# A change to a kernel

A Trainium2 kernel in Tile. Each change is traced through the code before it is run; then its result is given, and at the end why.

## The inputs

From the reference program:

~~~python
D_MODEL = 1024
BATCH = 1
SEQ = 512
DEPTH = 2
GRID_W = 64
CTX_LEN = 256
N_MIXERS = 2
N_CONV_LAYERS = (DEPTH + N_MIXERS - 1) // N_MIXERS
N_ATTN_LAYERS = DEPTH // N_MIXERS
HEAD_DIM = 128
N_HEADS = D_MODEL // HEAD_DIM
N_KV_HEADS = N_HEADS // 4
GQA_GROUP = N_HEADS // N_KV_HEADS
QKV_DIM = (N_HEADS + 2 * N_KV_HEADS) * HEAD_DIM
ROPE_THETA = 10000.0
ROPE_FREQS = HEAD_DIM // 4
Q_BLOCK = 128
D_FF = 2816
CONV_WIDTH = 3
N_SUBLAYERS = 3
N_MOD = 3
NORM_EPS = 1e-6
MACARON_WEIGHT = 0.5
kernel_name = "hybrid_conv_gqa_macaron_dit"
_drawn_inputs = setup_inputs
def setup_inputs(seed: int = 0) -> dict:
    key = jax.random.key(seed)
    ks = jax.random.split(key, 20)
    d, f = D_MODEL, D_FF
    nrm = jax.random.normal
    return {
        "x": nrm(ks[0], (BATCH, SEQ, d), jnp.float32),
        "c": nrm(ks[1], (BATCH, d), jnp.float32),
        "ctx": nrm(ks[2], (BATCH, CTX_LEN, d), jnp.float32),
        "c_ctx": nrm(ks[3], (d,), jnp.float32),
        "ada_w": nrm(ks[4], (DEPTH, d, N_SUBLAYERS * N_MOD * d), jnp.float32) * (0.5 * d ** -0.5),
        "ada_b": nrm(ks[5], (DEPTH, N_SUBLAYERS * N_MOD * d), jnp.float32) * 0.02,
        "norm_g": 1.0 + 0.02 * nrm(ks[6], (DEPTH, N_SUBLAYERS, d), jnp.float32),
        "final_g": 1.0 + 0.02 * nrm(ks[7], (d,), jnp.float32),
        "ffn_w_in": nrm(ks[8], (DEPTH, 2, d, 2 * f), jnp.float32) * d ** -0.5,
        "ffn_w_out": nrm(ks[9], (DEPTH, 2, f, d), jnp.float32) * f ** -0.5,
        "conv_w_in": nrm(ks[10], (N_CONV_LAYERS, d, 3 * d), jnp.float32) * d ** -0.5,
        "conv_w": nrm(ks[11], (N_CONV_LAYERS, CONV_WIDTH, d), jnp.float32) * CONV_WIDTH ** -0.5,
        "conv_w_out": nrm(ks[12], (N_CONV_LAYERS, d, d), jnp.float32) * d ** -0.5,
        "attn_w_qkv": nrm(ks[13], (N_ATTN_LAYERS, d, QKV_DIM), jnp.float32) * d ** -0.5,
        "attn_q_g": 1.0 + 0.02 * nrm(ks[14], (N_ATTN_LAYERS, HEAD_DIM), jnp.float32),
        "attn_k_g": 1.0 + 0.02 * nrm(ks[15], (N_ATTN_LAYERS, HEAD_DIM), jnp.float32),
        "attn_w_o": nrm(ks[16], (N_ATTN_LAYERS, N_HEADS * HEAD_DIM, d), jnp.float32) * (N_HEADS * HEAD_DIM) ** -0.5,
    }
def setup_inputs(seed=0):
    import zlib
    import numpy as np
    out = dict(_drawn_inputs(seed))
    spreads = {}
    factors = {'ctx': 5.278, 'norm_g': 4.064, 'final_g': 2.861, 'attn_q_g': 8.0, 'attn_k_g': 8.0}
    for name, (base, spread) in spreads.items():
        noise = np.random.default_rng([zlib.crc32(name.encode()), seed]).standard_normal(out[name].shape)
        drawn = base * np.exp(spread * noise) if base else spread * noise
        out[name] = __import__('jax').numpy.asarray(drawn.astype(out[name].dtype))
    for name, factor in factors.items():
        out[name] = (out[name] * factor).astype(out[name].dtype)
    return out
~~~

## The kernel

This version passes the check below. Parts that the changes do not touch are left out, as marked.

~~~python
import numpy as np
from contextlib import ExitStack, contextmanager
from types import SimpleNamespace
import concourse.bass as bass
import concourse.tile as tile
from concourse import mybir
from concourse._compat import with_exitstack
from concourse.masks import make_identity
F32 = mybir.dt.float32
F32R = mybir.dt.float32r
BF16 = mybir.dt.bfloat16
AF = mybir.ActivationFunctionType
ALU = mybir.AluOpType
AX = mybir.AxisListType
PSUM = bass.MemoryType.PSUM
P = 128
D = 1024
KC = D // P
F = 2816
FC = F // P
NL = 512
NX = 256
NT = NL + NX
NH = NT // 2
HEADS = 8
KVH = 2
HD = 128
EPS = 1e-6
GRID_W = 64
# ... lines 30 to 36 stand in the diff
LAT, CTX = 0, 1
BOTH = ((0, NL), (NL, NX))
HALVES = ((0, NL // 2), (NL // 2, NL // 2))
TOKENS = ((0, NH), (NH, NH))
ORDERED = {mybir.EngineType.PE, mybir.EngineType.SP}
CHAIN_ORDERED = {mybir.EngineType.DVE}
BOOT_ORDERED = {mybir.EngineType.DVE, mybir.EngineType.Activation}
VECTORS = (("cvec", 2 * KC), ("ada_b", 18 * KC), ("norm_g", 6 * KC), ("final_g", KC), ("conv_w", 3 * KC), ("attn_q_g", 2), ("attn_k_g", 2))
LN_EXP = "natural_log_exp_and_others"
RAWS = 5
GD_TAGS = ("g1", "g2", "c22")
GRANULES = 8
AHEAD = 3
WO_EARLY = 2
PRODUCTS = {"M1": ("A11", "B11", "A"), "M2": ("A12", "B21", "B"), "M3": ("S4", "B22", "C"), "M4": ("A22", "T4", "A"),
            "M5": ("S1", "T1", "C"), "M6": ("S2", "T2", "A"), "M7": ("S3", "T3", "A")}
T_SLOTS = {"B11": (0, 1), "B21": (2, 3), "B12": (4, 5), "T4": (4, 5), "T1": (6, 7), "B22": (8, 9), "T2": (10, 11), "T3": (12, 13)}
F_SLOTS = {(0, 0): 12, (1, 0): 13, (0, 1): 10, (1, 1): 11}
HELD_AFTER_T = ((6, 7), (10, 11), (8, 9))
LAST_T_SLOTS = {"B11": (0, 1), "B21": (2, 3), "B12": (6, 7), "T4": (6, 7), "T1": (8, 13), "B22": (9, 10), "T2": (11, 12), "T3": (4, 5)}
LAST_F_SLOTS = {(0, 0): 4, (1, 0): 5, (0, 1): 11, (1, 1): 12}
HELD_AFTER_LAST_T = ((8, 13), (11, 12), (9, 10))
HELD_AFTER_HEADS = ((6, 7), (9, 10))
def segments(off, n):
    out = []
    if off < NL:
        out.append((LAT, off, min(off + n, NL) - off))
    if off + n > NL:
        out.append((CTX, max(off, NL), off + n - max(off, NL)))
    return out
def product_order(count, parts, direct, boot=False):
    ends = {}
    at = 0
    for pi, n in enumerate(parts):
        at += n
        ends[at - 1] = pi
    order = []
    def done(c):
        if c in ends:
            order.append((ends[c], "out"))
    if boot:
        order += [(c, half + k) for half, k in ("00", "01", "10") for c in range(direct)]
        order += [(c, "11") for c in range(direct)]
    else:
        order += [(c, h + k) for h in "01" for c in range(2) for k in "01"]
        for c in range(2, direct):
            order += [(c, "10"), (c, "00"), (c, "11"), (c, "01")]
    order += [(direct, m) for m in ("M1", "M2")]
    for c in range(direct):
        done(c)
    order += [(direct, m) for m in ("M5", "M6")]
    for c in range(direct + 1, count):
        order += [(c, "M1"), (c, "M2"), (c - 1, "M7"), (c, "M5"), (c, "M6"), (c - 1, "M4")]
        if c == count - 1:
            order.append((c, "M7"))
        order.append((c - 1, "M3"))
        done(c - 1)
    order += [(count - 1, "M4"), (count - 1, "M3")]
    done(count - 1)
    return order
@with_exitstack
def backbone(ctx: ExitStack, tc: tile.TileContext, a: dict, out: bass.AP):
# ... lines 99 to 101 left out
    xp = ctx.enter_context(tc.tile_pool(name="xp", bufs=1))
    tmp = ctx.enter_context(tc.tile_pool(name="tmp", bufs=4))
    wp = ctx.enter_context(tc.tile_pool(name="wp", bufs=3))
# ... lines 105 to 108 left out
    def psum(**tags):
        with ExitStack() as st:
            for tag, n in tags.items():
# ... lines 112 to 120 left out
    vec, at = {}, 0
# ... lines 122 to 142 left out
    bias = ctile("bias", [P, BOOT_DIRECT, 2, 2])
    def slot(n, shape, name, dt=F32R):
# ... lines 145 to 165 left out
                t = wp.tile([P, D], F32, name=f"raw{n}", tag="raw", bufs=RAWS)[:, : u * k * P]
# ... lines 167 to 189 left out
    def place(n, where, k):
# ... lines 191 to 194 left out
        elif where[0] == "home":
            return [t[:, : k * P].rearrange("p (k c) -> p k c", c=P) for t in homes[where[1]]()]
        else:
            key, pair, j = where
            if key + str(pair) not in held_tiles:
                held_tiles[key + str(pair)] = [slot(s, [3, D // 2], f"{key}{s}") for s in pair]
            return [t[:, j, : k * P].rearrange("p (k c) -> p k c", c=P) for t in held_tiles[key + str(pair)]]
        return [t[:, z, : k * P].rearrange("p (k c) -> p k c", c=P) for z in range(2)]
    def w_fill(most=1 << 30):
        end = state["next"] + most
        while state["next"] < min(len(stream), end):
# ... lines 206 to 240 left out
    def add_plain(raw, u, ks, where=None, event=None, pinned=False):
# ... lines 242 to 251 left out
    def add_out(w, k0, npart, held=None, key="", events=(None, None), home=lambda m: None, pinned=lambda m: False):
        for m in range(0, KC, 2):
            n = raw_add(w[:, m : m + 2, k0 : k0 + npart, :], (2, npart), 2)
            for u in range(2):
                mm = m + u
                if held and mm // 3 < len(held):
                    add_plain(n, u, slice(0, npart), (key, held[mm // 3], mm % 3), events[mm // 3], pinned(mm))
                else:
                    add_plain(n, u, slice(0, npart), home(mm), None, pinned(mm))
    def add_products(key, sources, order, parts, direct, out_w, held, home=lambda c, kh: None, between=None):
        raw = {}
        seen = set()
        def need(c, which):
            if (c, which) not in raw:
                raw[c, which] = raw_add(sources[c][which], (1, KC), 2 if c < direct else 1)
        for c, which in ((0, 0), (0, 1), (1, 0), (1, 1)):
            need(c, which)
        for c, m in order:
            if m == "out":
                last = c == len(parts) - 1
                outs = out_w(c)
                add_out(*outs, held=held if last else None, key=f"{key}held", events=((key, "M5"), (key, "M6"), (key, "M3")))
                continue
            for which in range(2):
                need(c, which)
            if (c, m) == (0, "10") and between:
                between()
            if c >= direct:
                add_product(raw[c, 0], raw[c, 1], m)
            elif (c, m[1]) not in seen:
                seen.add((c, m[1]))
                k0 = 4 * int(m[1])
                for which in range(2):
                    where = home(c, int(m[1]))
                    add_plain(raw[c, which], 0, slice(k0, k0 + 4), where and ("home", (*where, which)))
    def add_product(g, u, m):
        def quad(q):
            return raw_tiles[g if q < 2 else u][0][:, 0, slice(4 * (q % 2), 4 * (q % 2) + 4)]
        def sub(o, x, y):
            dve.tensor_tensor(out=quad(o), in0=quad(x), in1=quad(y), op=ALU.subtract)
        def make(dh, dl):
            if m == "M1":
                split(dh, dl, quad(0))
            elif m == "M2":
                split(dh, dl, quad(1))
            elif m == "M5":
                sub(0, 0, 2)
                dve.tensor_tensor(out=quad(2), in0=quad(2), in1=quad(3), op=ALU.add)
                split(dh, dl, quad(2))
            elif m == "M6":
                sub(2, 3, 0)
                split(dh, dl, quad(2))
            elif m == "M7":
                split(dh, dl, quad(0))
            elif m == "M4":
                split(dh, dl, quad(3))
            else:
                sub(1, 1, 2)
                split(dh, dl, quad(1))
# ... lines 311 to 317 stand in the diff
        conv_pairs += [((j, 0), (j, 1)), ((j + 1, 0), (j + 1, 1)), ((j, 2), (j + 1, 2))]
    def starts(parts):
        out = [0]
        for n in parts:
            out.append(out[-1] + n)
        return out
    boot_raws = {}
# ... lines 325 to 335 stand in the diff
        ffn_products(0, 0, lambda c, kh: ("late", c) if kh and c < 2 else None, gate_raws)
        sources = [[a["conv_w_in"][j][:, u] for j, u in pair] for pair in conv_pairs]
        add_products("c01", sources, conv_order, (6, 6), CONV_DIRECT, lambda p: (a["conv_w_out"], 4 * p, 4), HELD_AFTER_T)
        ffn_products(0, 2)
        ffn_products(1, 0)
        add_units(a["attn_w_qkv"][0], lambda u, k0: ("slot", 12 + u, 4) if k0 else None, ("f10", "M7"))
        for t in range(1, 5):
            add_units(a["attn_w_qkv"][t])
        n = [raw_add(a["attn_w_qkv"][5][:, u : u + 1], (1, KC), 2) for u in range(2)]
        for q in range(4):
            add_plain(n[q // 2], 0, slice(4 * (q % 2), 4 * (q % 2) + 4))
        early = range(4, 4 + WO_EARLY)
        add_out(a["attn_w_o"], 0, 4, home=lambda m: ("home", ("wo", m - 4)) if m in early else None, pinned=lambda m: m >= 2)
        add_out(a["attn_w_o"], 4, 4, HELD_AFTER_HEADS, "oheld", ("head5", "head7"), pinned=lambda m: m < 6)
        ffn_products(1, 2)
    w_list()
    silu_c = ctile("silu_c", [P, KC, 2])
    ada_tasks = []
    ada_done = set()
    boot_tiles = {}
    def ada_setup(bp):
        act.activation(silu_c, cvec, AF.Sigmoid)
        dve.tensor_mul(silu_c, silu_c, cvec)
        wide = boot_tiles["silu"] = bp.tile([P, KC, 32], F32, name="silu_p", tag="silu_p")
        dve.memset(wide, 0.0)
        dve.tensor_copy(wide[:, :, :2], silu_c)
        ident = boot_tiles["ident"] = bp.tile([P, P], F32, name="identb", tag="identb")
        make_identity(nc, ident)
        boot_tiles["sums"] = bp.tile([P, 4, 2], F32, name="ads", tag="ads")
    def ada_put(i, hm, src_ps, vs):
        ks = slice(4 * (hm % 2), 4 * (hm % 2) + 4)
        to = slice(vs.start, vs.stop)
        bias = ada_b[:, i, hm // 2, ks].unsqueeze(2).to_broadcast((P, 4, len(vs)))
        dve.tensor_tensor(out=mods[i][:, hm // 2, ks, to], in0=src_ps[:, :, to], in1=bias, op=ALU.add)
    def ada_load(i, hm, places):
# ... lines 371 to 377 left out
    def ada_direct(i, hm, loaded, tag, turned="S"):
# ... lines 379 to 392 left out
        sums = boot_tiles["sums"]
        dve.tensor_reduce(out=sums, in_=pt.rearrange("p j (g c) -> p j c g", g=4)[:, :, :2, :], axis=AX.X, op=ALU.add)
        ada_put(i, hm, sums, range(2))
# ... lines 396 to 423 left out
    def ada_list():
        tasks = [(i, hm) for i in range(2) for hm in range(18) if i or hm > 5]
        at = 0
        for key, end in ADA_BY.items():
            steps = []
            for kh in range(2):
                steps += [lambda kh=kh: silu_load(kh)] + [rest] * 3
                for t in range(at, end):
# ... lines 432 to 436 left out
            at = end
    def bg_start(key, pool, order, direct, total):
        first, last = 10 if key == "c01" else 12, 7 * (total - 2 - direct) - 1
        n = room = 0
        for c, m in order:
            if m == "out":
                room += KC * OUT_SHARE * (first <= n < last)
            elif c >= direct:
                n += 1
                room += first <= n <= last
        pace.update(n=0, done=0, first=first, room=room, used=0, steps=sum(t < ADA_BY.get(key, 30) for t, _ in ada_tasks))
        ahead.update(pool=pool, depth={"c01": 2, "f00": 4}.get(key, 5), limit=KC * ADA_BY.get(key, 30), start=ahead.get("limit", 0))
# ... lines 449 to 583 left out
    def opening(i, s):
        rs = {}
        def rstd(grp, parts):
            rs[grp] = norm_rstd(grp, *parts)
# ... lines 588 to 627 left out
        def sums(which, p):
            if which == "T1":
                minus(full[0, 0], full[0, 1], full[0, 0], p)
            elif which == "T2":
                minus(full[0, 0], full[1, 1], full[0, 0], p)
            elif which == "T3":
                if p == 0:
                    full["T3"] = gp.tile([P, 4, geo.half], F32, name="fT3", tag="G1")
                minus(full["T3"], full[1, 1], full[0, 1], p)
            else:
                if p == 0:
                    full["T4"] = gp.tile([P, 4, geo.half], F32, name="fT4", tag="G3")
                minus(full["T4"], full[1, 0], full[0, 0], p)
        def sum_parted(which, p):
# ... lines 642 to 651 left out
        def parts(tok):
            rs["parts", tok] = norm_parts(geo.tokens[tok])
        def root(tok):
            rstd(geo.tokens[tok], rs["parts", tok])
        def root_sum(tok):
            rs["sum", tok] = root_of(*rs["parts", tok], geo.tokens[tok][1])
# ... lines 658 to 666 left out
        return dict(rs=rs, evict=evict, start=start, early=early, shift_columns=shift_columns, squares=squares, square=square, square_sum=square_sum, fill=w_fill, parts=parts, root=root, root_sum=root_sum, root_rest=root_rest, normed=normed, modulated=modulated, parted=parted, sums=sums, sum_parted=sum_parted)
    def mm3(ps, wh, wl, xh, xl, first, last, **kw):
        pe.matmul(ps, wh, xh, start=first, stop=False, **kw)
        pe.matmul(ps, wh, xl, start=False, stop=False, **kw)
        pe.matmul(ps, wl, xh, start=False, stop=last, **kw)
# ... lines 672 to 688 left out
    def project(grp, units, ps, interleave=False, mid=None, hooks={}):
        off, n = grp
        up = list(zip(units, ps))
        order = [(k, q) for k in range(KC) for q in up] if interleave else [(k, q) for q in up for k in range(KC)]
        for q, (k, (unit, p)) in enumerate(order):
            hook = hooks.get(q, mid if 2 * q == len(order) else None)
# ... lines 695 to 705 left out
    def out_steps(groups, passes, gh, gl, npart, after, alloc, width, scarce=0):
# ... lines 707 to 721 left out
        held = []
        major = width == 3
        for m0 in range(0, KC, width):
            ms = range(m0, min(m0 + width, KC))
            units = [w_ahead(scarce) if scarce else w_get() for _ in ms]
            if after:
                run(passes[0], ms, units, major)
                held.append((ms, units))
                for m in ms:
                    sq_add(m, passes[0])
# ... lines 732 to 743 left out
        if after:
            in_order()
            steps = iter(after(passes[0], norm_parts(passes[0])))
            flat = [(m, u) for ms, units in held for m, u in zip(ms, units)]
            n2 = 1 if width == 3 else 2
            behind = PASS_STEPS[n2]
            for j in range(0, KC, n2):
                ms, units = zip(*flat[j : j + n2])
                run(passes[1], ms, units, False)
                for what, n in behind.get(j, ()):
# ... lines 754 to 758 left out
                    else:
                        for m in n:
                            sq_add(m, passes[1])
# ... lines 762 to 765 left out
            pending.extend(after(passes[1], norm_parts(passes[1])))
# ... lines 767 to 770 left out
    def out_close(gh, gl, npart, op, narrow=False):
# ... lines 772 to 784 left out
        held = []
        for m0 in range(0, KC, 3):
# ... lines 787 to 789 left out
            held += zip(ms, units)
# ... lines 791 to 795 left out
        op["parts"](0)
# ... lines 797 to 799 left out
                  5: [("modulated", 1, 0, 1), ("parted", 1, 0, 0, "lo"), ("parted", 1, 0, 1, "hi"), ("squares", 1, [4])], 6: [("parted", 1, 0, 1, "lo"), ("squares", 1, [5])], 7: [("squares", 1, [6])]}
        if narrow:
            behind = NARROW
        for m, unit in held:
            run(two, [m], [unit])
            for name, *args in behind.get(m, ()):
                op[name](*args)
        w_done()
        held_tiles.clear()
    NARROW = {0: [("squares", 1, [0])], 1: [("root", 0), ("square", 1, 1), ("normed", 0, 0, 0), ("modulated", 0, 0, 0, "odd")],
              2: [("parted", 0, 0, 0, "hi"), ("normed", 0, 0, 1), ("modulated", 0, 0, 1, "odd"), ("parted", 0, 0, 0, "lo"), ("square_sum", 1, 1)],
              3: [("parted", 0, 0, 1, "hi"), ("normed", 1, 0, 0), ("modulated", 1, 0, 0, "odd"), ("parted", 0, 0, 1, "lo"), ("square", 1, 2)],
              4: [("parted", 1, 0, 0, "hi"), ("normed", 1, 0, 1), ("modulated", 1, 0, 1, "odd"), ("square_sum", 1, 2), ("parted", 1, 0, 0, "lo"), ("square", 1, 3)],
              5: [("parted", 1, 0, 1, "hi"), ("square_sum", 1, 3), ("square", 1, 4), ("parted", 1, 0, 1, "lo"), ("square", 1, 5)],
              6: [("square_sum", 1, 4), ("square", 1, 6), ("square_sum", 1, 5)], 7: [("square", 1, 7), ("square_sum", 1, 6), ("square_sum", 1, 7), ("parts", 1)]}
    LAST_OPENING = {(0, 0): [("fill", 2)], (2, 1): [("root", 1), ("normed", 0, 1, 0), ("modulated", 0, 1, 0, "odd"), ("parted", 0, 1, 0, "hi"), ("normed", 0, 1, 1)],
                    (2, 2): [("modulated", 0, 1, 1, "odd"), ("parted", 0, 1, 0, "lo"), ("parted", 0, 1, 1, "hi"), ("normed", 1, 1, 0)],
                    (2, 3): [("modulated", 1, 1, 0, "odd"), ("parted", 0, 1, 1, "lo"), ("parted", 1, 1, 0, "hi"), ("normed", 1, 1, 1)],
                    (3, 0): [("modulated", 1, 1, 1, "odd"), ("parted", 1, 1, 0, "lo"), ("parted", 1, 1, 1, "hi")]}
    OPENING = {(0, 0): [("squares", 1, [7])], (0, 2): [("parts", 1)], (2, 0): [("root", 1)],
               (2, 1): [("normed", 0, 1, 0), ("modulated", 0, 1, 0, "short"), ("parted", 0, 1, 0, "hi"), ("normed", 0, 1, 1)],
               (2, 2): [("modulated", 0, 1, 1, "short"), ("parted", 0, 1, 0, "lo"), ("parted", 0, 1, 1, "hi"), ("normed", 1, 1, 0)],
               (2, 3): [("modulated", 1, 1, 0, "short"), ("parted", 0, 1, 1, "lo"), ("parted", 1, 1, 0, "hi"), ("normed", 1, 1, 1)],
               (3, 0): [("modulated", 1, 1, 1, "short"), ("parted", 1, 1, 0, "lo"), ("parted", 1, 1, 1, "hi")],
               (3, 1): [("parted", 1, 1, 1, "lo")], (4, 1): [("evict",)], (4, 2): [("sums", "T1", 0)], (4, 3): [("sums", "T1", 1)], (5, 0): [("sum_parted", "T1", 0)],
               (5, 1): [("sum_parted", "T1", 1)], (5, 3): [("sums", "T2", 0)], (6, 0): [("sums", "T2", 1)], (6, 2): [("sums", "T3", 0), ("sums", "T3", 1)]}
    def opening_hooks(op, count, last=False):
        def do(items):
            def go():
                for name, *args in items:
                    op[name](*args)
            return go
        items = OPENING
        if last:
            items = {at: what for at, what in OPENING.items() if at not in ((0, 0), (0, 2), (2, 0), (6, 2))} | LAST_OPENING
# ... lines 835 to 840 stand in the diff
            hooks[8] = do([("sums", "T3", 0), ("sums", "T3", 1)] * last + [("sum_parted", "T2", 0), ("sum_parted", "T2", 1)])
            hooks[10] = do([("sums", "T4", 0), ("sums", "T4", 1), ("sum_parted", "T3", 0), ("sum_parted", "T3", 1), ("sum_parted", "T4", 0), ("sum_parted", "T4", 1)])
        return hooks
    def out_phase(*args):
        for _ in out_steps(*args):
            pass
    def gated(gp, count, width, per, tags):
        got = []
        for z in "hl":
            chunks = []
            for f in range(0, count, per):
                t = gp.tile([P, per, width], F32R, name=f"g{z}{f}", tag=tags(z, f // per))
                chunks += [t[:, q, :] for q in range(per)]
            got.append(chunks)
        return got
    behind_outs = []
    def products(gp, key, order, parts, direct, chunk, straight, out_args, after, passes, hooks, hold):
        live = {}
        at = starts(parts)
        total = at[-1]
        pairs = [0]
        bg_start(key, stage["aw"], order, direct, total)
        def directly(n, c, m):
            half, kh = int(m[0]), int(m[1])
            st = live.setdefault(c, {"taken": {}, "used": {}})
            if kh not in st["taken"]:
                mark = len(taken)
                st[kh] = [w_get(0) for _ in range(2)]
                st["taken"][kh] = taken[mark:]
                del taken[mark:]
            if kh == 0:
                st["ps", half] = [ptile(t, (P, T[f"B1{half + 1}"][0].shape[-1])) for t in ("BS" if pairs[0] == 3 and key != "f00" else "AC")]
                pairs[0] += 1
            xh, xl = T[f"B{kh + 1}{half + 1}"]
            for k in range(4):
                for (wh, wl), ps in zip(st[kh], st["ps", half]):
                    mm3(ps, wh[:, k, :], wl[:, k, :], xh[:, k, :], xl[:, k, :], kh == 0 and k == 0, kh == 1 and k == 3)
                if (n, k) in hooks:
                    hooks[n, k]()
                if k == 2 and half and (key != "f00" or n in (9, 10)):
# ... lines 881 to 885 left out
            if kh == 1:
                evictions.append(lambda ps=st["ps", half]: straight(c, half, ps))
                if n not in hold:
                    evict()
        def product(c, m, scarce):
# ... lines 891 to 901 left out
            if c == total - 1:
                traced.add((key, m))
# ... lines 904 to 911 left out
            elif m == "M6":
                st["g2"] = qp.tile([P, geo.half], F32, name="g2", tag="g2", bufs=2)
                act.activation(st["g2"], ps, AF.Copy)
                chunk(c, "c11", st)
            elif m == "M7":
                dve.tensor_tensor(out=st["c22"], in0=ps, in1=st["c22"], op=ALU.add)
                chunk(c, "c22", st)
            elif m == "M4":
                chunk(c, "c21", st)
            else:
                dve.tensor_tensor(out=st["g2"], in0=ps, in1=st["g2"], op=ALU.add)
                chunk(c, "c12", st)
                live.pop(c)
        steps = [n for n, (c, m) in enumerate(order) if m != "out" and c < direct]
        scarce = AHEAD if key == "f12" else 0
        for n, (c, m) in enumerate(order):
            if (c, m) == (1, "out"):
                scarce = 0
            if m == "out":
                last = c == len(parts) - 1
                if last and isinstance(after, dict):
                    out_close(*out_args(c), after)
                elif last and after == "end":
                    out_last(*out_args(c), gp)
                else:
                    out_phase(geo.groups, passes, *out_args(c), after if last else None, out_banks, 3, scarce)
                    if n in hooks:
                        hooks[n]()
                    for go in behind_outs:
                        go()
                    behind_outs.clear()
            elif c < direct:
                directly(n, c, m)
            else:
                product(c, m, scarce)
                bg()
            if n in hooks and m != "out":
                hooks[n]()
            if n == (steps[-1] + 2 if key == "f00" else steps[-1]):
                free_order()
    def ffn(gp, i, s, after, passes, hooks, boot=None):
        st_g, came = {}, {}
        parts = FFN_PARTS
# ... lines 955 to 961 stand in the diff
                st_g[p] = gated(gp, parts[p], 2 * geo.half, 2, lambda z, q: f"G{'hl'.index(z) * 2 + q}")
            return [x[f - at[p]] for x in st_g[p]]
        def chunk(f, what, st):
            if what == "c11":
                act.activation(st["g1"], st["g1"], AF.Silu)
            elif what == "c21":
                g1 = st["g1"]
                dve.tensor_mul(g1, g1, st["A"])
                gh, gl = g_of(f)
                split(gh[:, : geo.half], gl[:, : geo.half], g1)
            elif what == "c12":
                g2 = st["g2"]
                sig = act.activation(g2, g2, AF.Silu)
                if f == FC - 1:
                    tc.keep_in_program_order(sig)
                dve.tensor_mul(g2, g2, st["c22"])
                gh, gl = g_of(f)
                split(gh[:, geo.half :], gl[:, geo.half :], g2)
        def normed_late(f, ps):
            came[f] = [qp.tile([P, geo.half], F32, name="gd", tag=GD_TAGS[f], bufs=2) for _ in range(2)]
            for t, p in zip(came[f], reversed(ps)):
                dve.tensor_mul(t, p, boot["rs"][geo.tokens[0]])
                yield
        def shifted_late(f, ps):
            (up, t), (c0, c1) = came.pop(f), (bias[:, f, z, :] for z in range(2))
            for c, p in zip((c0, c1), ps):
                dve.tensor_copy(c, p[:, geo.half :])
            yield
            act.activation(t, t, AF.Silu, bias=c0[:, LAT : LAT + 1])
            yield
            dve.scalar_tensor_tensor(out=t, in0=up, scalar=c1[:, LAT : LAT + 1], in1=t, op0=ALU.add, op1=ALU.mult)
            yield
            yield from g_parts(f, 0, t)
        def g_parts(f, half, t):
            off, n = geo.tokens[half]
            def go():
                gh, gl = g_of(f)
                act.activation(gh[:, off : off + n], t, AF.Copy)
                yield
                dve.tensor_tensor(out=gl[:, off : off + n], in0=t, in1=gh[:, off : off + n].bitcast(F32), op=ALU.subtract)
            if f < 2:
                yield from go()
            else:
                behind_outs.append(lambda: list(go()))
        def straight(f, half, ps):
            if f == half == 0:
                gates.append(lambda: gate_vec(i, s, True))
            if boot and not half:
                yield from normed_late(f, ps)
                return
            if boot:
                yield from shifted_late(f, ps)
            tag = GD_TAGS[f] if boot else "c22" if f == 2 else f"g{1 + half}"
            t = qp.tile([P, geo.half], F32, name="gd", tag=tag, bufs=2)
            act.activation(t, ps[0][:, : geo.half], AF.Silu)
            yield
            dve.tensor_mul(t, t, ps[1][:, : geo.half])
            yield
            yield from g_parts(f, half, t)
# ... lines 1021 to 1027 stand in the diff
            p = j // 4
            if p not in st_z:
                st_z[p] = gated(gp, 4, NT, 2, lambda z, q: f"G{'hl'.index(z) * 2 + q}")
            return [x[j % 4] for x in st_z[p]]
        LATP, CTXP = 1, NL + 3
        def u_at(off):
            return LATP + off if off < NL else CTXP + off - NL
        def mixed(j, off, n):
            u, q = us[j], u_at(off)
            y = tmp.tile([P, NL], F32, name="cy", tag="t")[:, :n]
            act.activation(y, u[:, q - 1 : q - 1 + n], AF.Copy, scale=conv_k[:, 0, j : j + 1])
            dve.scalar_tensor_tensor(out=y, in0=u[:, q : q + n], scalar=conv_k[:, 1, j : j + 1], in1=y, op0=ALU.mult, op1=ALU.add)
            dve.scalar_tensor_tensor(out=y, in0=u[:, q + 1 : q + 1 + n], scalar=conv_k[:, 2, j : j + 1], in1=y, op0=ALU.mult, op1=ALU.add)
            return y
        def gate_out(j, half, b):
            off, n = TOKENS[half]
            zh, zl = z_of(j)
            for v, o, w in segments(off, n):
                y = mixed(j, o, w)
                dve.tensor_mul(y, y, b[:, o - off : o - off + w])
                split(zh[:, o : o + w], zl[:, o : o + w], y)
        def chunk(c, what, st):
            jj, kind = divmod(c, 3)
            j = 2 * jj + (kind if kind < 2 else 0)
            if kind < 2:
                if what == "c21":
                    u = u_new(j)
                    dve.tensor_mul(u[:, LATP : LATP + NH], st["g1"], st["A"])
                elif what == "c12":
                    for v, o, w in segments(*TOKENS[1]):
                        dve.tensor_mul(us[j][:, u_at(o) : u_at(o) + w], st["g2"][:, o - NH : o - NH + w], st["c22"][:, o - NH : o - NH + w])
            elif what == "c22":
                gate_out(j, 0, st["g1"])
            elif what == "c21":
                gate_out(j + 1, 0, st["A"])
# ... lines 1063 to 1070 left out
        def straight(c, half, ps):
# ... lines 1072 to 1085 left out
        def out_args(p):
            zh, zl = st_z.pop(p)
            return zh, zl, 4
        with tc.tile_pool(name="conv", bufs=1) as cp:
            products(gp, "c01", conv_order, (6, 6), CONV_DIRECT, chunk, straight, out_args, after, passes, hooks, (1, 3))
    def attention(gp, i, s):
        isq = HD ** -0.5
        kh, kl = ([gp.tile([P, NT], F32R, name=f"k{z}{g}", tag=f"k{z}{g}") for g in range(KVH)] for z in "hl")
        vh, vl = ([gp.tile([P, 6, HD], F32R, name=f"v{z}{g}", tag=f"v{z}{g}") for g in range(KVH)] for z in "hl")
        rq = gp.tile([P, 4, HEADS], F32, name="rq", tag="rq")
        nrq = gp.tile([P, 4, HEADS], F32, name="nrq", tag="nrq")
        qf = []
        ident = gp.tile([P, P], F32, name="ident", tag="ident")
        make_identity(nc, ident)
        wo_homes = [gp.tile([P, 2, D // 2], F32R, name=f"wo{q}", tag=f"wo{q}") for q in range(WO_EARLY)]
        for q, t in enumerate(wo_homes):
            homes["wo", q] = lambda t=t: [t[:, 0, :], t[:, 1, :]]
        with tc.tile_pool(name="rope", bufs=1) as rp, psum(Q=1, B=2, A=4, S=1):
# ... lines 1104 to 1114 left out
            def k_head(p, u, grp):
# ... lines 1116 to 1118 left out
                parts = parts_of(t, n, HD)
# ... lines 1120 to 1124 left out
                def post():
                    r = tmp.tile([P, NL], F32, name="hr", tag="t")[:, :n]
                    rstd_of(*parts, n, HD, r)
# ... lines 1128 to 1141 left out
            def behind(n):
# ... lines 1143 to 1146 left out
                hooks = {2: post} if waiting else {}
                if n:
                    begin()
                    hooks |= {7: post} if n == 1 else {3: begin, 6: post}
                return hooks
            def q_project(h, n, tag="A"):
# ... lines 1153 to 1158 left out
                project(lat, unit, [p], hooks=behind(n))
                w_done()
                heads.append(lambda: q_head(p, h))
            def k_project(grp, n):
                ps = banks(grp, 2, own=(grp is lat))
                project(grp, wk, ps, interleave=(grp is lat), hooks=behind(n))
# ... lines 1165 to 1215 left out
        with tc.tile_pool(name="core", bufs=2) as cp, psum(O=1, T=2, C=2), ExitStack() as more:
# ... lines 1217 to 1300 left out
    def out_last(gh, gl, npart, gp):
        one, two = geo.tokens
        held, roots = [], {}
        ones = gp.tile([P, P], F32, name="ones", tag="ones")
        eps = gp.tile([P, two[1]], F32, name="epsw", tag="epsw")
# ... lines 1306 to 1324 left out
        for m in range(KC):
            unit = w_get()
            held.append(unit)
# ... lines 1328 to 1333 left out
        parts = norm_parts(one)
        sums = ptile("S")[:, : two[1]]
        def add(t, first=False, last=False):
            pe.matmul(sums, ones, t, start=first, stop=last)
        def square(m):
# ... lines 1339 to 1343 left out
            else:
                t = gp.tile([P, two[1]], F32, name="sq", tag="sq", bufs=2)
# ... lines 1346 to 1351 left out
        for m, unit in enumerate(held):
# ... lines 1353 to 1356 left out
            if m == 2:
                root = ptile("A")[:, : one[1]]
                for t in parts:
                    pe.matmul(root, ones_r, t, start=(t is parts[0]), stop=(t is parts[1]))
# ... lines 1361 to 1365 left out
            elif m == 6:
                add(eps, first=True)
                last = sq
            else:
                add(ssq[0][:, two[0] : two[0] + two[1]])
                add(last)
                add(sq, last=True)
# ... lines 1373 to 1378 left out
        rsqrt(roots[two], sums, P, two[1], D)
# ... lines 1380 to 1385 left out
    def then(i, s, layout):
        def go(grp, parts):
# ... lines 1388 to 1392 left out
            return [lambda: rs.append(norm_rstd(grp, *parts))] + norm_steps(i, s, grp, rs, layout)
        return go
    with tc.tile_pool(name="apool", bufs=1) as apool, tc.tile_pool(name="g0", bufs=1) as gp, tc.tile_pool(name="qp", bufs=1) as qp, psum(A=3, B=1, C=3, S=1):
# ... lines 1396 to 1409 left out
        def aw_pool():
            with tc.tile_pool(name="aw", bufs=1) as stage["aw"]:
                yield
        with tc.tile_pool(name="boot", bufs=1) as bp, aw_pool():
# ... lines 1414 to 1417 left out
            raw_homes[5] = lambda: gp.tile([P, D], F32, name="raw5", tag="G0")
            late = {}
            def late_tile(tag, q):
                if tag not in late:
                    late[tag] = gp.tile([P, 3, D // 2], F32R, name=f"late{tag}", tag=tag)
# ... lines 1423 to 1450 left out
            def do(*items):
                def go():
                    for name, *args in items:
                        own[name](*args) if name in own else op[name](*args)
                return go
# ... lines 1456 to 1459 left out
                   "gate0": lambda n: run(gate0, n), "gate1": lambda n: run(gate1, n), "fill": w_fill, "raws": raw_fill, "put": scale_put}
            hooks = {(0, 0): do(("fill", 2)), (0, 1): do(("squares", 0, range(4))), (0, 2): do(("fill", 2)), (0, 3): do(("scale1", 1)),
                     (1, 0): do(("squares", 0, range(4, 8)), ("fill", 2)), (1, 1): do(("scale1", 1)), (1, 2): do(("scale1", 1)), (1, 3): do(("put",)),
                     (2, 0): do(("early", 1)), (2, 1): do(("parts", 0)), (2, 2): do(("fill", 2)), (2, 3): do(("fill", 2)),
                     (3, 0): do(("root", 0)), (3, 1): do(("squares", 1, range(KC))), (3, 3): do(("parts", 1)),
                     (4, 1): do(("shift0", 1)), (4, 2): do(("shift0", 1)), (4, 3): do(("shift0", 1), ("evict",), ("root_sum", 1), ("shift0", 1), ("root_rest", 1)),
                     (5, 0): do(("normed", 0, 1, 0), ("modulated", 0, 1, 0, "short"), ("normed", 0, 1, 1), ("parted", 0, 1, 0, "hi", 2), ("shift_columns", 0), ("parted", 0, 1, 0, "lo")),
                     (5, 1): do(("shift1", 1)), (5, 2): do(("shift1", 1)),
                     (5, 3): do(("shift1", 1), ("modulated", 0, 1, 1, "short"), ("normed", 1, 1, 0), ("parted", 0, 1, 1), ("normed", 1, 1, 1)),
                     (6, 0): do(("shift1", 1), ("evict",), ("modulated", 1, 1, 0), ("parted", 1, 1, 0, "both", 2), ("shift_columns", 1)),
                     (6, 1): do(("modulated", 1, 1, 1), ("normed", 0, 0, 0), ("parted", 1, 1, 1)),
                     (6, 2): do(("gate0", 1), ("modulated", 0, 0, 0), ("normed", 0, 0, 1), ("parted", 0, 0, 0)), (6, 3): do(("gate0", 1)),
                     (7, 0): do(("gate0", 1), ("raws",), ("modulated", 0, 0, 1), ("normed", 1, 0, 0), ("parted", 0, 0, 1)),
                     (7, 1): do(("modulated", 1, 0, 0), ("normed", 1, 0, 1), ("sums", "T1", 0), ("parted", 1, 0, 0)),
                     (7, 3): do(("gate0", 1), ("modulated", 1, 0, 1), ("sums", "T1", 1), ("parted", 1, 0, 1)),
                     (8, 0): do(("sum_parted", "T1", 0), ("sum_parted", "T1", 1), ("sums", "T2", 0), ("sums", "T2", 1)), (8, 2): do(("gate1", 1)), (8, 3): do(("gate1", 1)), (9, 0): do(("gate1", 1), ("raws",)), (9, 1): do(("gate1", 1)),
                     (11, 0): do(("fill", 2), ("sums", "T3", 0), ("sums", "T3", 1)), (11, 2): do(("fill", 2), ("sum_parted", "T2", 0), ("sum_parted", "T2", 1)),
                     14: do(("sums", "T4", 0), ("sums", "T4", 1), ("sum_parted", "T3", 0), ("sum_parted", "T3", 1), ("sum_parted", "T4", 0), ("sum_parted", "T4", 1))}
            op1 = opening(0, 1)
            ffn(gp, 0, 0, op1, TOKENS, hooks, op)
        op2 = opening(0, 2)
        with aw_pool():
            conv(gp, 0, 1, op2, TOKENS, opening_hooks(op1, 12))
        op3 = opening(1, 0)
        with aw_pool():
            ffn(gp, 0, 2, op3, TOKENS, opening_hooks(op2, 8))
        with aw_pool():
            ffn(gp, 1, 0, then(1, 1, "full"), BOTH, opening_hooks(op3, 8))
        assert not ada_tasks
    with tc.tile_pool(name="g1", bufs=1) as gp:
        stage["ssq"] = lambda: gp.tile([P, NT], F32, name="ssq", tag="ssq")
        heads = attention(gp, 1, 1)
    geo.__dict__.update(tokens=HALVES, half=NL // 2, groups=((0, NL),), t_slots=LAST_T_SLOTS, f_slots=LAST_F_SLOTS)
    op4 = opening(1, 2)
    with tc.tile_pool(name="g2", bufs=1) as gp, tc.tile_pool(name="qp2", bufs=1) as qp, psum(S=1, B=1, A=3, C=3):
# ... lines 1495 to 1501 stand in the diff
    col = (t % GRID_W).astype(np.float32)
    inv = (np.float32(ROPE_THETA) ** (-np.arange(NF, dtype=np.float32) / np.float32(NF))).astype(np.float32)
    c = np.empty((P, NL), np.float32)
    s = np.empty((P, NL), np.float32)
    for ax, pos in enumerate((row, col)):
        ang = inv[:, None] * pos[None, :]
        for half in range(2):
            sl = slice(64 * half + 32 * ax, 64 * half + 32 * ax + 32)
            c[sl] = np.cos(ang)
            s[sl] = np.sin(ang) if half else -np.sin(ang)
    return c, s
def _layout(i):
    def arr(name):
        return np.asarray(i[name])
    def vec(v):
        return v.reshape(*v.shape[:-1], KC, P)
    o = {}
    xt = np.concatenate([arr("x")[0], arr("ctx")[0]], axis=0).T
    o["x"] = xt.reshape(KC, P, NT)
    o["cvec"] = np.stack([vec(arr("c")[0]).T, vec(arr("c_ctx")).T], axis=-1)
    w = arr("ada_w").reshape(2, KC, P, 18, 512)
    o["ada_w"] = w[:1, :, :, :6].transpose(0, 3, 2, 1, 4)
    w = arr("ada_w").reshape(2, 2, 512, 18, 4, P).transpose(0, 3, 1, 4, 5, 2).reshape(36, 2, 4, P, 512)
    o["ada_t"] = w[6:]
    o["crow"] = np.stack([arr("c")[0].reshape(2, 512), arr("c_ctx").reshape(2, 512)], axis=1)
    o["ada_b"] = arr("ada_b").reshape(2, 9, KC, P).transpose(3, 0, 1, 2)
    o["norm_g"] = vec(arr("norm_g")).transpose(3, 0, 1, 2)
    o["final_g"] = vec(arr("final_g")).T
    o["ffn_w_in"] = arr("ffn_w_in").reshape(4, KC, P, 2, FC, P).transpose(0, 4, 2, 3, 1, 5)
    o["ffn_w_out"] = arr("ffn_w_out").reshape(4, FC, P, KC, P).transpose(0, 2, 3, 1, 4)
    w = arr("conv_w_in")[0].reshape(KC, P, 3, KC, P).transpose(3, 1, 2, 0, 4)
    o["conv_w_in"] = w[:, :, [1, 2, 0]]
    o["conv_w"] = vec(arr("conv_w")[0]).transpose(2, 0, 1)
    o["conv_w_out"] = arr("conv_w_out")[0].reshape(KC, P, KC, P).transpose(1, 2, 0, 3)
    w = arr("attn_w_qkv")[0].reshape(KC, P, 6, 2, P)
# ... lines 1537 to 1545 left out
    return {k: np.ascontiguousarray(v, dtype=np.float32) for k, v in o.items()}
def kernel(**inputs):
# ... lines 1548 to 1552 left out
    for name, v in _layout(inputs).items():
# ... lines 1554 to 1561 left out
~~~

## The check

Each version is built for the chip and then run in the instruction-level simulator with its race detector on. The run must end, and the outputs must be finite and agree with the reference within bounds. A version can fail by a data race, a semaphore race, a deadlock, NaN or inf, wrong values, a read of memory that it has not written, or a refusal by the build. The simulator fills memory that was never written with NaN and refuses most reads of bytes that still belong to an earlier tile. Tile gives a tile its slot at its first write; tiles of one tag take their slots in the order in which the code first writes them, while other ready work may be reordered; a deadlock over slots is found when the kernel is built.

## Change 1, to the kernel above

~~~diff
--- before.py
+++ after.py
@@ -30,7 +30,7 @@
 ROPE_THETA = 10000.0
 NF = HD // 4
 FFN_PARTS = (2, 4, 4, 4, 4, 4)
-FFN_DIRECT, CONV_DIRECT, BOOT_DIRECT = 2, 3, 3
+FFN_DIRECT, CONV_DIRECT, BOOT_DIRECT = {"f00": 3, "f02": 2, "f10": 2, "f12": 3}, 3, 3
 ADA_BY = {"f00": 10, "c01": 12, "f02": 19, "f10": 30}
 OUT_SHARE = 4
 CONV_PARTS = (4, 4)
@@ -311,7 +311,7 @@
                 raw_used(g)
                 raw_used(u)
         stream.append((None, None, 4, make))
-    ffn_order = {boot: product_order(FC, FFN_PARTS, BOOT_DIRECT if boot else FFN_DIRECT, boot) for boot in (False, True)}
+    ffn_order = {key: product_order(FC, FFN_PARTS, direct, key == "f00") for key, direct in FFN_DIRECT.items()}
     conv_order = product_order(12, (6, 6), CONV_DIRECT)
     conv_pairs = []
     for j in range(0, KC, 2):
@@ -325,11 +325,11 @@
     def w_list():
         def ffn_products(i, s, home=lambda c, kh: None, between=None):
             b = 2 * i + s // 2
-            boot = (i, s) == (0, 0)
+            key = f"f{i}{s}"
             held = {(1, 0): HELD_AFTER_T[:2], (1, 2): HELD_AFTER_LAST_T}.get((i, s), HELD_AFTER_T)
             sources = [[a["ffn_w_in"][b, f][:, z] for z in range(2)] for f in range(FC)]
             f0 = starts(FFN_PARTS)
-            add_products(f"f{i}{s}", sources, ffn_order[boot], FFN_PARTS, BOOT_DIRECT if boot else FFN_DIRECT, lambda p: (a["ffn_w_out"][b], f0[p], FFN_PARTS[p]), held, home, between)
+            add_products(key, sources, ffn_order[key], FFN_PARTS, FFN_DIRECT[key], lambda p: (a["ffn_w_out"][b], f0[p], FFN_PARTS[p]), held, home, between)
         def gate_raws():
             for hm in (4, 5):
                 boot_raws[hm] = [raw_add(a["ada_w"][0, hm, :, k : k + 2, :].rearrange("p k (j c) -> p k j c", c=P), (2, 4), 2) for k in range(0, KC, 2)]
@@ -835,6 +835,8 @@
         hooks = {at: do(what) for at, what in items.items()}
         if count > 8:
             hooks[7, 0], hooks[7, 2] = do([("sum_parted", "T2", 0)]), do([("sum_parted", "T2", 1)])
+            if last:
+                hooks[7] = do([("sums", "T3", 0), ("sums", "T3", 1)])
             hooks[8, 0] = do([("sums", "T4", 0), ("sums", "T4", 1), ("sum_parted", "T3", 0), ("sum_parted", "T3", 1)])
             hooks[9, 1] = do([("sum_parted", "T4", 0), ("sum_parted", "T4", 1)])
         else:
@@ -955,7 +957,7 @@
         at = starts(parts)
         part = {f: p for p in range(len(parts)) for f in range(at[p], at[p + 1])}
         key = f"f{i}{s}"
-        order = ffn_order[bool(boot)]
+        order = ffn_order[key]
         def g_of(f):
             p = part[f]
             if p not in st_g:
@@ -1021,7 +1023,7 @@
         def out_args(p):
             gh, gl = st_g.pop(p)
             return gh, gl, parts[p]
-        products(gp, key, order, parts, BOOT_DIRECT if boot else FFN_DIRECT, chunk, straight, out_args, after, passes, hooks, (3, 4, 5) if boot else (1, 3))
+        products(gp, key, order, parts, FFN_DIRECT[key], chunk, straight, out_args, after, passes, hooks, (3, 4, 5) if boot else (1, 3))
     def conv(gp, i, s, after, passes, hooks):
         st_z, us = {}, {}
         def z_of(j):
@@ -1495,7 +1497,7 @@
         stage["ssq"] = lambda: gp.tile([P, NT], F32, name="ssq", tag="ssq")
         stage["aw"] = None
         out_close(*heads, 4, op4, True)
-        ffn(gp, 1, 2, "end", None, opening_hooks(op4, 8, True))
+        ffn(gp, 1, 2, "end", None, opening_hooks(op4, 12, True))
 def _rope_tables():
     t = np.arange(NL)
     row = (t // GRID_W).astype(np.float32)
~~~

### Trace

**1. The hunks in order.**
- `FFN_DIRECT` becomes a dict: f02 and f10 stay at 2, f00 takes 3 (the former `BOOT_DIRECT`), and f12 goes from 2 to 3. `BOOT_DIRECT` stays 3 for `bias`.
- `ffn_order` is keyed by phase name.
- `w_list` passes `ffn_order[key]` and `FFN_DIRECT[key]` to `add_products`.
- `opening_hooks` gets `hooks[7]` with the two T3 sums for `count > 8` and `last`. It touches `full["T3"]` (tag G1), `full[1, 1]` and `full[0, 1]`.
- `ffn` uses `order = ffn_order[key]`, and `products` gets `FFN_DIRECT[key]`.
- The last `ffn` call gets `opening_hooks(op4, 12, True)`, so f12 leaves the `else` branch with `hooks[8]` and `hooks[10]`.

**2. Do list and consumer agree on order?** `add_products` and `products` both read `ffn_order[key]` and `FFN_DIRECT[key]`. Keys f00, f02, f10 and f12 are exactly the four `ffn` calls. For f00, `product_order(FC, FFN_PARTS, 3, True)` is as before; f02 and f10 still have 2 and False. Only f12 changes order.

**3. The order of f12, by hand.** With direct = 3 and no boot:
- n=0..3: (0,"00"), (0,"01"), (1,"00"), (1,"01")
- n=4..7: (0,"10"), (0,"11"), (1,"10"), (1,"11")
- n=8..11: (2,"10"), (2,"00"), (2,"11"), (2,"01")
- n=12, 13: (3,"M1"), (3,"M2")
- n=14: (0,"out"), since `ends` has 1 -> 0
- n=15, 16: (3,"M5"), (3,"M6")
- a middle trip, c=10: M1, M2 of 10, M7 of 9, M5, M6 of 10, M4, M3 of 9, then part 2 out
- the end: (21,"M7") before (20,"M3"), then (21,"M4"), (21,"M3"), part 5 out.

Weights of c=2 are `raw_add(..., 2)` and plain, consumed by `w_get` for kh=0 and kh=1 in first-seen order. `add_products` appends at (2,"10") and then (2,"11"), which is when `directly` fetches them.

**4. Does column f=2 work in `straight` without boot?** The tag is `"c22" if f == 2`, allocated from `qp`. `g_parts` for f=2 defers through `behind_outs`, which runs after `out_phase` at n=14, so `g_of(2)` is first written after part 0's gates have been read. The gate chunks of part 0 are G0 and G2 only (`per` = 2, count 2). For the fourth pair PSUM tags are "BS", and the new `psum(S=1, B=1, A=3, C=3)` has both. Nothing fails here on printed lines.

**5. Which hooks now fire for f12.** `items` drops (0,0), (0,2), (2,0) and (6,2) of `OPENING` and adds `LAST_OPENING`. Relevant sequence:
- (4,2), (4,3): sums T1; (5,0), (5,1): sum_parted T1
- (5,3), (6,0): sums T2, which writes `full[0, 0]`
- (6,2): removed, so no T3 sums here
- (7,0): sum_parted T2 p=0; (7,2): sum_parted T2 p=1
- 7: sums T3, p=0 and 1
- (8,0): sums T4, sum_parted T3
- (9,1): sum_parted T4.

The key 7 is an int, called by `if n in hooks and m != "out": hooks[n]()`, after `directly` returns. The keys (7,0) and (7,2) are called inside `directly`, in its k loop. So T3 is summed after T2 has been parted.

**6. Does T2's parting take bytes that T3 still reads?** `LAST_T_SLOTS` has `"T2": (11, 12)`. `LAST_F_SLOTS` has `(0, 1): 11, (1, 1): 12`. The last call sets `t_slots=LAST_T_SLOTS, f_slots=LAST_F_SLOTS` before `op4 = opening(1, 2)`. The T3 sum is `minus(full["T3"], full[1, 1], full[0, 1], p)`: its two sources live in slots 12 and 11. T2's high and low parts are the next tiles of those slots. The body of `sum_parted` is left out, but the tables give its destination, and `HELD_AFTER_LAST_T` with events M5, M6, M3 confirms that (11, 12) is the pair freed after M6, the product that uses T2.

The other callers keep the opposite order: with count 12 and not last, (6,2) runs T3 before (7,0); the old last branch put `[("sums", "T3", 0), ("sums", "T3", 1)] * last` in front of `sum_parted` T2. In the changed version the first write of slot 11 or 12 precedes, in code order, the last read of `full[0, 1]` or `full[1, 1]`.

**7. What follows from that?** A new tile gets its slot once the old tile is released, and the release depends on all accessors of the old tile, the T3 subtractions included. So T2's first write waits for T3's sums. Could T3's sums run first? `BOOT_ORDERED = {mybir.EngineType.DVE, mybir.EngineType.Activation}`, and for f12 `products` calls `free_order()` only at `n == steps[-1]`, here n=11. This points to DVE still being held in program order at n=7. The T2 split's low part is then ahead of T3's subtraction on DVE, while the split needs the slot that the subtraction must release. That is a cycle over slots.

The helper that begins the ordering and the engine of `minus` are in left-out lines. If nothing held DVE, a scheduler might move T3 forward and clear the cycle.

**8. Remaining places.** sum_parted T3 writes (4, 5), the slots of `full[0, 0]` and `full[1, 0]`; the T4 sums that read them come first in the same hook, which is right. sum_parted T4 at (9,1) writes (6, 7), B12's slots; B12 is last read at n=8, (2,"10"), since n=9 is (2,"00"). fT3 on G1 and fT4 on G3 do not meet part 0's G0 and G2, and part 1's gates come after n=14.

**9. Weighing.** One fault stands out: `hooks[7]` puts the reads of slots 11 and 12 after the writes that replace them. No value would be silently wrong, since Tile makes the new tile wait for the old one's readers; with DVE in program order the wait cannot end, and the build would find it. The residual doubt is whether DVE is ordered at that point. The forecast is a deadlock over slots at build time.

Verdict before the run: it deadlocks (chance of passing: 7 in 100).

### Result

The version deadlocked.

~~~text
DeadlockException: Deadlock detected!
Tile raw273_20855 (needed by I-20856, InstDMACopy from kernel.py::173) is waiting for a slot of tag 'raw' of pool 'wp' (bufs=5); all of that tag's slots are held by raw268_20234, raw269_20245, raw270_20300, raw271_20584, raw272_20589.
Tile tT2h_20834 (needed by I-20836, InstActivation from kernel.py::147) is waiting for a slot of tag 'T11' of pool 'xp' (bufs=1); all of that tag's slots are held by f01_20657.
If the tiles on a line above must be live at the same time, raise bufs= for their tag or give some of them another tag.
  line 1559, in kernel: with _tile.TileContext(nc) as tc, tc.manual_schedule(engines=ORDERED):
~~~

## Trying a fix

Steps 6 and 7 found this fault: `tT2h` waits for `T11`, whose only slot `f01` (`full[0, 1]`) holds until `hooks[7]` sums T3. The `raw` line likely follows from that stall. T3's sums must precede `hooks[7, 0]`; key 6 does that and keeps the change.

~~~diff
--- before.py
+++ after.py
@@ -837,5 +837,5 @@
             hooks[7, 0], hooks[7, 2] = do([("sum_parted", "T2", 0)]), do([("sum_parted", "T2", 1)])
             if last:
-                hooks[7] = do([("sums", "T3", 0), ("sums", "T3", 1)])
+                hooks[6] = do([("sums", "T3", 0), ("sums", "T3", 1)])
             hooks[8, 0] = do([("sums", "T4", 0), ("sums", "T4", 1), ("sum_parted", "T3", 0), ("sum_parted", "T3", 1)])
             hooks[9, 1] = do([("sum_parted", "T4", 0), ("sum_parted", "T4", 1)])
~~~

The integer key 6 fires after the sixth direct step returns, before `hooks[7, 0]` and `hooks[7, 2]` part T2, so both readers of slots 11 and 12 precede their new tiles. `fT3` takes `G1` earlier, but part 0 uses only `G0` and `G2`. A second fault could hide in the deferred third column, which holds both `c22` buffers until part 0's output; f00 does likewise, so a pass is likely. Chance of passing: 82 in 100.

The patched version passed the check.

The run confirms that summing T3 at key 6 clears the deadlock and that no second fault stops the check; it was not run on a chip. "after the sixth direct step returns" miscounts: n starts at 0, so key 6 follows the seventh. The patch cures the fault, keeps f12's three direct columns and only sums T3 one step earlier. That the `raw` line followed from the stall was a guess, which the pass supports. The lines in which the products take `c22` are left out, so the doubt about the third column rested on the run and not on printed code.

## Why change 1 failed

The rule comes from the way that Tile releases slots: a slot is free only after the old tile's last reader, so each read of the old tile has to be able to run before the new tile's first write. Before the change, f12 took the count 8 branch, whose `hooks[8]` lists the T3 sums before `sum_parted` T2. That DVE's program order closed the cycle is likely; the code that starts this ordering is left out.

On a chip. The build stops while the instructions are being ordered, so no program exists and nothing reaches a chip.

The trace in hindsight. Step 6 decided it, finding T3's sources in T2's slots, with step 7 adding the cycle. Recounted, and holding in step 3 and step 8: f12's (0,"out") at n=14, the last direct step at n=11, B12's last read at n=8.

Step 7 rested on left-out lines for the engine of `minus` and the start of DVE's ordering. The result settles that the scheduler did not move the T3 sums forward, but not which engine's order held them. The message's line on `raw` was not foreseen. The trace named no second fault, and the patched version passed with the T3 sums moved and nothing else altered.

To carry over. When a change moves steps, check for each tile that takes over another's slot that every read of the old tile can run before the new tile's first write. On an engine kept in program order, no such read may stand in the code behind work that waits for that write. Check it separately for each slot table and each branch of the hooks, here `last` with a count above 8.
